# A change to a kernel

A Trainium2 kernel in Tile for eight cores. Each change is traced through the code before it is run; then its result is given, and at the end why.

## The inputs

From the reference program:

~~~python
D_MODEL = 1024
BATCH = 1
SEQ = 1024
DEPTH = 1
POOL_GROUPS = 4
POOL_WINDOWS = (2, 4, 8, 16)
POOL_GROUP_W = 128
POOL_W = POOL_GROUPS * POOL_GROUP_W
POOL_OUT_GROUP_W = D_MODEL // POOL_GROUPS
ATTN_HEADS = 16
HEAD_DIM = 64
ATTN_W = ATTN_HEADS * HEAD_DIM
Q_BLOCK = 128
N_BRANCH = 2
IN_W = POOL_W + 3 * ATTN_W + ATTN_HEADS + N_BRANCH * D_MODEL
PEER_HEADS = 8
N_KEYS = 128
N_EXPERTS = N_KEYS * N_KEYS
PEER_HALF = 128
PEER_KEY_DIM = 2 * PEER_HALF
PEER_TOPK = 16
TOK_CHUNK = 128
N_MOD = 6
EPS = 1e-6
NEG_INF = -1e30
kernel_name = "hybrid_pool_fox_peer_adaln_block"
_drawn_inputs = setup_float32
def setup_float32(seed: int = 0) -> dict:
    key = jax.random.key(0)
    ks = jax.random.split(key, 20)
    nrm = jax.random.normal
    d = D_MODEL
    x = nrm(ks[0], (BATCH, SEQ, d), jnp.float32)
    c = nrm(ks[1], (BATCH, d), jnp.float32)
    w_mod = nrm(ks[2], (DEPTH, d, N_MOD * d), jnp.float32) * (0.5 * d ** -0.5)
    b_mod = nrm(ks[3], (DEPTH, N_MOD * d), jnp.float32) * 0.02
    norm1_g = 1.0 + 0.02 * nrm(ks[4], (DEPTH, d), jnp.float32)
    w_in = nrm(ks[5], (DEPTH, d, IN_W), jnp.float32) * d ** -0.5
    b_f = jax.random.uniform(ks[6], (DEPTH, ATTN_HEADS), jnp.float32, 1.0, 4.0)
    w_pool = nrm(ks[7], (DEPTH, POOL_GROUPS, POOL_GROUP_W, POOL_OUT_GROUP_W), jnp.float32) * POOL_GROUP_W ** -0.5
    pool_scale = 1.0 + 0.02 * nrm(ks[8], (DEPTH, d), jnp.float32)
    w_out = nrm(ks[9], (DEPTH, d, d), jnp.float32) * d ** -0.5
    norm2_g = 1.0 + 0.02 * nrm(ks[10], (DEPTH, d), jnp.float32)
    peer_w_query = nrm(ks[11], (DEPTH, d, PEER_HEADS * PEER_KEY_DIM), jnp.float32) * d ** -0.5
    peer_sub_keys = nrm(ks[12], (DEPTH, PEER_HEADS, 2, N_KEYS, PEER_HALF), jnp.float32) * PEER_HALF ** -0.5
    peer_u = nrm(ks[13], (DEPTH, N_EXPERTS, d), jnp.float32) * d ** -0.5
    peer_v = nrm(ks[14], (DEPTH, N_EXPERTS, d), jnp.float32) * PEER_HEADS ** -0.5
    final_g = 1.0 + 0.02 * nrm(ks[15], (d,), jnp.float32)
    return {"x": x, "c": c, "w_mod": w_mod, "b_mod": b_mod, "norm1_g": norm1_g,
            "w_in": w_in, "b_f": b_f, "w_pool": w_pool, "pool_scale": pool_scale,
            "w_out": w_out, "norm2_g": norm2_g, "peer_w_query": peer_w_query,
            "peer_sub_keys": peer_sub_keys, "peer_u": peer_u, "peer_v": peer_v,
            "final_g": final_g}
def setup_float32(seed=0):
    import zlib
    import numpy as np
    out = dict(_drawn_inputs(seed))
    spreads = {}
    factors = {'norm1_g': 5.014, 'pool_scale': 19.243, 'norm2_g': 31.448, 'final_g': 7.76}
    for name, (base, spread) in spreads.items():
        noise = np.random.default_rng([zlib.crc32(name.encode()), seed]).standard_normal(out[name].shape)
        drawn = base * np.exp(spread * noise) if base else spread * noise
        out[name] = __import__('jax').numpy.asarray(drawn.astype(out[name].dtype))
    for name, factor in factors.items():
        out[name] = (out[name] * factor).astype(out[name].dtype)
    return out
def setup_inputs():
    return {k: jnp.asarray(v).astype(jnp.bfloat16) for k, v in setup_float32(0).items()}
~~~

## The kernel

This version passes the check below. Parts that the changes do not touch are left out, as marked.

~~~python
import numpy as np
import ml_dtypes
import concourse.bass as bass
from concourse import mybir
from concourse.kernels.custom_comms import mesh
ALL = ("core_a", "core_b", "hbm")
G = [list(range(8))]
F32 = mybir.dt.float32
BF = mybir.dt.bfloat16
U32 = mybir.dt.uint32
AF = mybir.ActivationFunctionType
OP = mybir.AluOpType
AX = mybir.AxisListType
K = 1024
def input_shard_spec():
    return {
        "w_mod": (None, ALL, None),
        "c": (None, ALL),
        "b_f": (None, ALL),
        "w_pool": (None, ("core_a", "core_b"), None, "hbm"),
        "pool_scale": (None, ALL),
        "peer_u": (None, ALL, None),
        "peer_v": (None, ALL, None),
    }
def _tables():
    bf = ml_dtypes.bfloat16
    ident = np.eye(128, dtype=np.float32).astype(bf)
    tri = np.where(np.arange(128)[None, :] <= np.arange(128)[:, None], 0.0, -1e30).astype(bf)
    iota = np.broadcast_to(np.arange(128, dtype=np.float32), (128, 128)).astype(bf)
    ones = np.ones((128, 128), dtype=bf)
    triu = (np.arange(128)[:, None] <= np.arange(128)[None, :]).astype(np.float32).astype(bf)
    cst = np.concatenate([ident, tri, iota, ones, triu], axis=1)
    fsel = np.zeros((128, 1), dtype=np.float32)
    fsel[32] = fsel[96] = -1.0
# ... lines 35 to 45 left out
def kernel(tc, ins, outs):
    nc = tc.nc
    V, S, P, T, SY = nc.vector, nc.scalar, nc.gpsimd, nc.tensor, nc.sync
# ... lines 49 to 52 left out
    with tc.sbuf_pool(name="arena", bufs=1) as pool, tc.psum_pool(name="ps", bufs=1) as psp:
        def at(off_k, shape, dt, name, bufs=1):
            return pool.tile(shape, dt, name=name, tag=name, offset=int(off_k * K), bufs=bufs)
        misc = [192 * K]
        def keep(shape, dt, name):
            n = int(np.prod(shape[1:])) * mybir.dt.size(dt)
            o = misc[0]
            misc[0] += (n + 31) // 32 * 32
            return pool.tile(shape, dt, name=name, tag=name, offset=o, bufs=1)
        def psa(shape, dt, name):
            return psp.tile(shape, dt, name=name, tag="a", bufs=4)
        def psb(shape, dt, name):
            return psp.tile(shape, dt, name=name, tag="b", bufs=2)
# ... lines 66 to 70 left out
        ident, tri, iota = cst[:, 0:128], cst[:, 128:256], cst[:, 256:384]
        ones, triu = cst[:, 384:512], cst[:, 512:640]
        S.dma_start(out=ident, in_=cst_d[:, 0:128])
        wm = at(48, [128, 2048], BF, "wm")
        wm2 = at(20, [128, 4096], BF, "wm2")
# ... lines 76 to 87 left out
        def xload(*ii):
            for i in ii:
                SY.dma_start(out=xa[:, i, :], in_=xsrc[:, i, :])
# ... lines 91 to 95 left out
        vraw2 = at(62.5, [17, 128], BF, "vraw2")
        def vload(t, o, nm, n):
            S.dma_start(out=t[o:o + n, :], in_=ins[nm][0].rearrange("(k p) -> k p", p=128))
# ... lines 99 to 101 left out
        E = mybir.EngineType
        ms = tc.manual_schedule(engines={E.PE, E.Activation, E.DVE, E.Pool})
        ms.__enter__()
        warm = keep([128, 1], F32, "warm")
        S.activation(out=warm[:], in_=epsT[:], func=AF.Sqrt)
        vload(vraw2, 0, "norm2_g", 8)
        vload(vraw2, 16, "pool_scale", 1)
        S.dma_start(out=vraw2[8:16, :], in_=ins["final_g"].rearrange("(k p) -> k p", p=128))
        S.dma_start(out=bfT[:], in_=ins["b_f"][0:1, :].broadcast_to([128, 2]))
        qz = [at(124.5, [128, 1024], BF, "qz0"), at(126.5, [128, 1024], BF, "qz1")]
        kz = [at(128.5, [128, 1024], BF, "kz0"), at(130.5, [128, 1024], BF, "kz1")]
        vz = at(132.5, [128, 8, 128], BF, "vz")
        lz = at(162.25, [128, 2, 2, 8, 128], BF, "lz")
# ... lines 115 to 118 left out
        for _ in range(8):
# ... lines 120 to 122 left out
        V.memset(qz[1][0:64], 0.0)
        def modpart(w, n, nm):
            mps = psa([128, n], F32, "mps" + nm)
            for e in range(n):
                T.matmul(mps[:, e:e + 1], lhsT=w[:, e * 128:(e + 1) * 128], rhs=cT[:], start=True, stop=True)
            msend = keep([128, n], F32, "msend" + nm)
            msi = V.tensor_copy(out=msend[:], in_=mps[:])
            every = at(145 + int(nm), [128, 8, n], F32, "mev" + nm)
            mesh.tile_mesh_allgather_device(tc, every[:], msend[:], "R p f -> S p R f", replica_groups=G)
            return msi, every
        mod = keep([128, 48], F32, "mod")
        vecs = keep([128, 56], F32, "vecs")
        vecs2 = keep([128, 17], F32, "vecs2")
        def modsum(every, e0, n):
            m = mod[:, e0:e0 + n]
            V.tensor_reduce(out=m, in_=every[:].rearrange("p r f -> p f r"), axis=AX.X, op=OP.add)
            V.tensor_tensor(out=m, in0=m, in1=vecs[:, 8 + e0:8 + e0 + n], op=OP.add)
# ... lines 140 to 142 left out
        P.memset(qz[1][0:1], 1.0)
        P.memset(qz[1][32:33], 1.0)
        sh1, sc1, gt1 = mod[:, 0:8], mod[:, 8:16], mod[:, 16:24]
        sh2, sc2, gt2 = mod[:, 24:32], mod[:, 32:40], mod[:, 40:48]
        fsel = keep([128, 1], F32, "fsel")
        band = at(145, [128, 4, 128], BF, "band")
        wpool = keep([128, 128], BF, "wpool")
        skr = at(56, [128, 16, 128], BF, "skr")
        urs = [pool.tile([128, 1024], BF, name="ur", tag="ur", offset=64 * K, bufs=8) for j in range(8)]
        usrc = ins["peer_u"][0].rearrange("(j p) d -> p j d", p=128)
        def wload(nm, base):
            SY.dma_start(out=wn[nm][:], in_=wi[:, :, bass.ds(base, 128)])
        with tc.issue_after(msi.ins):
# ... lines 156 to 158 left out
            wload("u", (pid // 2) * 128)
            SY.dma_start(out=wm2[:], in_=ins["w_mod"][0, :, 2048:6144])
            SY.dma_start(out=fsel[:], in_=fsel_d[:, :])
            SY.dma_start(out=band[:], in_=band_d[bass.ds(pid, 1), :, :, :].rearrange("o p n f -> (o p) n f"))
            wload("ga", pid * 128 + 3600)
            wload("gb", pid * 128 + 4624)
            SY.dma_start(out=wpool[:], in_=ins["w_pool"][0, 0])
            SY.dma_start(out=cst[:, 128:640], in_=cst_d[:, 128:640])
        def late_loads():
            for t in [skr] + urs:
                V.memset((t[0:1, 0, 0:1] if len(t.shape) == 3 else t[0:1, 0:1]), 0.0)
            SY.dma_start(out=skr[:], in_=ins["peer_sub_keys"][0].rearrange("h s n c -> n (h s) c"))
            for j in range(8):
                SY.dma_start(out=urs[j][:], in_=ins["peer_u"][0, j * 128:(j + 1) * 128, :])
        ss = keep([128, 8], F32, "ss")
        rs_ = keep([128, 8], F32, "rs_")
        rsb = keep([128, 2, 8], BF, "rsb")
        rB = at(28, [128, 1024], F32, "rB")
        hA = at(32, [128, 8, 1024], BF, "hA")
        def xtr(i, e):
            t = (psb if i in (4, 5) else psa)([128, 8, 128], BF, "xps")
            for k in range(8):
                T.transpose(t[:, k, :], xa[:, i, k * 128:(k + 1) * 128], ident)
            (S.copy if e == "S" else V.tensor_copy)(out=hA[:, :, i * 128:(i + 1) * 128], in_=t[:])
        def tr2(t, q, k, src):
            for g in range(2):
                hs = slice(64 * g, 64 * g + 64)
                T.transpose(t[:, g, q, k, :], src[hs, :], ident[hs, hs])
        def xtr2(i0, e0, e1):
            t = psb([128, 2, 2, 8, 64], BF, "xps2")
            for q in range(2):
                for k in range(8):
                    tr2(t, q, k, xa[:, i0 + q, k * 128:(k + 1) * 128])
            for q, e in enumerate((e0, e1)):
                o = hA[:, :, (i0 + q) * 128:(i0 + q + 1) * 128].rearrange("p k (g e) -> p g k e", g=2)
                (S.copy if e == "S" else V.tensor_copy)(out=o, in_=t[:, :, q])
        def jkt():
            return at(184, [128, 1024], BF, "jk", bufs=2)
        def gram(i):
            t = psb([128, 128], F32, "gram")
            for k in range(8):
                h = hA[:, k, i * 128:(i + 1) * 128]
                T.matmul(t[:], lhsT=h, rhs=h, start=(k == 0), stop=(k == 7))
            V.scalar_tensor_tensor(out=jkt()[:, 0:128], in0=t[:], scalar=1.0, in1=ident, op0=OP.mult, op1=OP.mult,
                                   accum_out=ss[:, i:i + 1])
        def square(i, e):
            if e == "S":
                S.activation(out=jkt()[:], in_=xa[:, i, :], func=AF.Square, accum_out=ss[:, i:i + 1])
            else:
                V.scalar_tensor_tensor(out=jkt()[:], in0=xa[:, i, :], scalar=1.0, in1=xa[:, i, :], op0=OP.mult,
                                       op1=OP.mult, accum_out=ss[:, i:i + 1])
        def rsq(out, in_):
            S.activation(out=out, in_=in_, func=AF.Sqrt, bias=epsT[0:out.shape[0]], scale=1.0 / 1024)
            V.reciprocal(out=out, in_=out)
        def rstd(hf):
            hs = slice(4 * hf, 4 * hf + 4)
            rsq(rs_[:, hs], ss[:, hs])
            V.tensor_copy(out=rsb[:, 0, hs], in_=rs_[:, hs])
            V.tensor_tensor(out=rsb[:, 1, hs], in0=rs_[:, hs], in1=rsb[:, 0, hs], op=OP.subtract)
        def rbc(hf):
            t = psa([128, 512], F32, "rbp")
            for i in range(4):
                for s_ in range(2):
                    T.matmul(t[:, i * 128:(i + 1) * 128],
                             lhsT=rsb[:, s_, 4 * hf + i:4 * hf + i + 1].broadcast_to([128, 128]), rhs=ident,
                             start=(s_ == 0), stop=(s_ == 1))
            S.copy(out=rB[:, hf * 512:(hf + 1) * 512], in_=t[:])
        xtr(0, "V")
        xtr(1, "S")
        vps = psb([128, 74], BF, "vps")
        T.transpose(vps[:, 0:56], vraw[:], ident[0:56, 0:56])
        V.tensor_copy(out=vecs[:], in_=vps[:, 0:56])
        xtr(2, "S")
        gram(0)
        gram(1)
        modsum(every1, 0, 16)
        g1s = keep([128, 8], F32, "g1s")
        V.scalar_tensor_tensor(out=g1s[:], in0=sc1, scalar=1.0, in1=vecs[:, 0:8], op0=OP.add, op1=OP.mult)
        sh1b = keep([128, 2, 8], BF, "sh1b")
        V.tensor_copy(out=sh1b[:, 0], in_=sh1)
        V.tensor_tensor(out=sh1b[:, 1], in0=sh1, in1=sh1b[:, 0], op=OP.subtract)
        def wscale(nm, eng, k0=0, k1=8):
            n = wn[nm].shape[2]
            eng.tensor_tensor(out=wz[nm][:, k0:k1], in0=wn[nm][:, k0:k1],
                              in1=g1s[:, k0:k1].unsqueeze(2).broadcast_to([128, k1 - k0, n]), op=OP.mult)
        def wscale3(nm):
            for k in range(8):
                o, i_, g = wz[nm][:, k], wn[nm][:, k], g1s[:, k:k + 1]
                if k < 4:
                    V.tensor_scalar(out=o, in0=i_, scalar1=g, scalar2=None, op0=OP.mult)
                elif k < 6:
                    S.activation(out=o, in_=i_, func=AF.Copy, scale=g)
            wscale(nm, P, 6, 8)
        wscale3("v")
        vB = keep([128, 130], F32, "vB")
        bqp = keep([128, 3], F32, "bqp")
        def vbias():
            t = psa([128, 130], F32, "vbp")
            for k in range(8):
                for s_ in range(2):
                    T.matmul(t[:], lhsT=sh1b[:, s_, k:k + 1].broadcast_to([128, 128]), rhs=wn["v"][:, k, :],
                             start=(k == 0 and s_ == 0), stop=(k == 7 and s_ == 1))
            V.tensor_copy(out=vB[:], in_=t[:])
            V.tensor_tensor(out=vB[:, 128:130], in0=vB[:, 128:130], in1=bfT[:], op=OP.add)
        def cbias(n, nm, c):
            t = psa([128, 1], F32, "cbp")
            for k in range(8):
                for s_ in range(2):
                    T.matmul(t[:], lhsT=wn[nm][:, k, :], rhs=sh1b[:, s_, k:k + 1],
                             start=(k == 0 and s_ == 0), stop=(k == 7 and s_ == 1))
            V.tensor_scalar(out=bqp[:, n:n + 1], in0=t[:], scalar1=c, scalar2=None, op0=OP.mult)
        ps05 = keep([128, 1], F32, "ps05")
        def zmm(w, hf, name):
            t = psa([128, 512], F32, name)
            for k in range(8):
                T.matmul(t[:], lhsT=w[:, k, 0:128], rhs=hA[:, k, hf * 512:(hf + 1) * 512],
                         start=(k == 0), stop=(k == 7))
            return t
        def tk(ap, hf):
            return ap[:, hf * 512:(hf + 1) * 512]
        pl = at(48, [128, 1024], BF, "pl")
        yaG = at(52, [128, 1024], F32, "yaG")
        tgb = at(149.25, [128, 1024], BF, "tgb")
        zvt = at(176, [128, 8, 130], F32, "zvt")
        zvp = {}
        def zv_mm(i0, n):
            t = psa([128, 3, 130], F32, "zv")
            for i in range(n):
                for k in range(8):
                    T.matmul(t[:, i, :], lhsT=hA[:, k, (i0 + i) * 128:(i0 + i + 1) * 128], rhs=wz["v"][:, k, :],
                             start=(k == 0), stop=(k == 7))
                zvp[i0 + i] = t[:, i, :]
        def zv_out(i0, n):
            for i in range(i0, i0 + n):
                V.scalar_tensor_tensor(out=zvt[:, i, :], in0=zvp[i], scalar=rs_[:, i:i + 1], in1=vB[:],
                                       op0=OP.mult, op1=OP.add)
        def vcopy(hf):
            hs = slice(4 * hf, 4 * hf + 4)
            P.tensor_copy(out=vz[:, hs, :], in_=zvt[:, hs, 0:128])
        def zu_mm(t, tiles):
            for i in tiles:
                for k in range(8):
                    T.matmul(t[:, i % 4, :], lhsT=hA[:, k, i * 128:(i + 1) * 128], rhs=wz["u"][:, k, :],
                             start=(k == 0), stop=(k == 7))
        def zu_hi(hf, t):
            for i in range(4):
                j = 4 * hf + i
                S.activation(out=ut[:, 0, j, :], in_=t[:, i, :], func=AF.Copy, scale=rs_[:, j:j + 1])
        def zu_lo(hf, t):
            for i in range(4):
                j = 4 * hf + i
                V.scalar_tensor_tensor(out=ut[:, 1, j, :], in0=t[:, i, :], scalar=rs_[:, j:j + 1], in1=ut[:, 0, j, :],
                                       op0=OP.mult, op1=OP.subtract)
        zqp = {}
        def zq_mm(hf):
            zqp[hf] = zmm(wz["q"], hf, "zq")
        def zq_out(hf):
            t = zqp[hf]
            z = at(16, [128, 512], F32, "zt", bufs=2)
            V.scalar_tensor_tensor(out=z[:], in0=t[:], scalar=0.125, in1=tk(rB, hf), op0=OP.mult, op1=OP.mult)
            for a in range(2):
                hs = slice(64 * a, 64 * a + 64)
                S.activation(out=tk(qz[a][hs], hf), in_=z[hs], func=AF.Identity, bias=bqp[hs, 0:1])
        def zk_mm(hf):
            zqp[2 + hf] = zmm(wz["k"], hf, "zk")
        def zk_out(hf):
            t = zqp[2 + hf]
            V.tensor_tensor(out=tk(kz[0][0:64], hf), in0=t[0:64], in1=tk(rB[0:64], hf), op=OP.mult)
            V.tensor_tensor(out=tk(kz[1][64:128], hf), in0=t[64:128], in1=tk(rB[64:128], hf), op=OP.mult)
        def pooling(hf):
            t = psa([128, 4, 128], F32, "pool")
            for i in range(4 * hf, 4 * hf + 4):
                if i:
                    terms = [(0, i, 0, 128), (1, i, 0, 128), (0, i - 1, 1, 16), (1, i - 1, 1, 16)]
                else:
                    terms = [(0, 0, 2, 128), (0, 0, 3, 128), (1, 0, 2, 128)]
                for n, (s_, ti, b, w) in enumerate(terms):
                    T.matmul(t[:, i % 4, 0:w], lhsT=ut[:, s_, ti, :], rhs=band[:, b, 0:w], start=(n == 0),
                             stop=(n == len(terms) - 1))
            (S.copy if hf else V.tensor_copy)(out=tk(pl, hf), in_=t[:].rearrange("p i t -> p (i t)"))
        fx = keep([128, 2, 8, 2], F32, "fx")
        fb = keep([128, 2, 2, 8, 2], BF, "fb")
        def forget0():
            zf = zvt[:, :, 128:130]
            S.activation(out=fx[:, 0], in_=zf, func=AF.Softplus, scale=-1.0)
        def forget1():
            for a in range(2):
                V.tensor_tensor_scan(out=fx[:, 1, :, a], data0=ones[:, 0:8], data1=fx[:, 0, :, a], initial=0.0,
                                     op0=OP.mult, op1=OP.add)
            V.tensor_tensor(out=fx[:, 1], in0=fx[:, 1], in1=fx[:, 0], op=OP.subtract)
            V.tensor_copy(out=fb[:, 0], in_=fx[:])
            V.tensor_tensor(out=fb[:, 1], in0=fx[:], in1=fb[:, 0], op=OP.subtract)
            for s_ in range(2):
                for a in range(2):
                    c0 = 64 * (1 - a)
                    for c1 in (c0, c0 + 32):
                        V.tensor_copy(out=lz[:, s_, :, :, c1], in_=fb[:, s_, :, :, a])
        fps, fhi = [], at(172, [128, 1024], BF, "fhi")
        def frows_mm():
            fps.append(psb([128, 1024], F32, "fps"))
            for i in range(8):
                for n, (s_, kd) in enumerate(((0, 0), (0, 1), (1, 0), (1, 1))):
                    T.matmul(fps[0][:, i * 128:(i + 1) * 128], lhsT=lz[:, s_, kd, i, :], rhs=(ones if kd else triu),
                             start=(n == 0), stop=(n == 3))
        def frows_hi():
            for hf in range(2):
                S.copy(out=tk(fhi, hf), in_=tk(fps[0], hf))
        def frows_kz():
            for hf in range(2):
                for a in range(2):
                    hs = slice(64 - 64 * a, 128 - 64 * a)
                    V.scalar_tensor_tensor(out=tk(kz[a][hs], hf), in0=tk(fhi[hs], hf), scalar=fsel[hs, 0:1],
                                           in1=tk(fps[0][hs], hf), op0=OP.mult, op1=OP.add)
        def gate_out(n, hf, t):
            z = at(16, [128, 512], F32, "zt", bufs=2)
            V.tensor_tensor(out=z[:], in0=t[:], in1=tk(rB, hf), op=OP.mult)
            c = 1 if n == "ga" else 2
            S.activation(out=tk((yaG if n == "ga" else tgb)[:], hf), in_=z[:], func=AF.Tanh, scale=0.5,
                         bias=bqp[:, c:c + 1])
        def gate(n, hf):
            gate_out(n, hf, zmm(wz[n], hf, "z" + n))
        def yap(hf):
            cs = slice(hf * 512, (hf + 1) * 512)
            t2 = psa([128, 512], F32, "yap")
            T.matmul(t2[:], lhsT=wpool[:], rhs=pl[:, cs], start=True, stop=True)
            t2s = at(141 + 2 * hf, [128, 512], F32, "t2s%d" % hf)
            S.activation(out=t2s[:], in_=t2[:], func=AF.Copy, scale=ps05[:])
            V.scalar_tensor_tensor(out=yaG[:, cs], in0=yaG[:, cs], scalar=1.0, in1=t2s[:], op0=OP.add, op1=OP.mult)
        gram(2)
        vbias()
        xtr(3, "V")
        zv_mm(0, 3)
        wscale3("q")
        gram(3)
        zv_mm(3, 1)
        rstd(0)
        zv_out(0, 4)
        vcopy(0)
        zq_mm(0)
        rbc(0)
        wscale3("k")
        square(4, "S")
        cbias(0, "q", 0.125)
        zq_out(0)
        xtr2(4, "V", "V")
        square(5, "V")
        zk_mm(0)
        zk_out(0)
        square(6, "S")
        square(7, "V")
        xtr2(6, "S", "S")
        wscale("u", P)
        rstd(1)
        S.activation(out=warm[:], in_=rs_[:, 7:8], func=AF.Softplus, scale=0.0)
        zv_mm(4, 2)
        zv_out(4, 2)
        zv_mm(6, 2)
        zv_out(6, 2)
        forget0()
        zq_mm(1)
        rbc(1)
        zq_out(1)
        vcopy(1)
        vps2 = psa([128, 18], BF, "vps2")
        T.transpose(vps2[:, 0:17], vraw2[:], ident[0:17, 0:17])
        V.tensor_copy(out=vecs2[:, 0:16], in_=vps2[:, 0:16])
        V.tensor_scalar(out=ps05[:], in0=vps2[:, 16:17], scalar1=0.5, scalar2=None, op0=OP.mult)
        zk_mm(1)
        msi2, every2 = modpart(wm2, 32, "2")
        late_loads()
        forget1()
        zk_out(1)
        for n, nm in enumerate(("ga", "gb")):
            wz[nm] = at(2 * n, [128, 8, 128], BF, "wz" + nm)
            wscale(nm, P)
        xT = keep([128, 8, 128], BF, "xT")
        P.tensor_copy(out=xT[:], in_=hA[:, :, bass.ds(pid * 128, 128)])
        zu0 = psa([128, 4, 128], F32, "zu")
        zu_mm(zu0, range(4))
        frows_mm()
        frows_hi()
        S.activation(out=warm[:], in_=warm[:], func=AF.Exp, scale=0.0)
        cbias(1, "ga", 0.5)
        cbias(2, "gb", 0.5)
        frows_kz()
        zu_hi(0, zu0)
        wout = at(176, [128, 8, 1024], BF, "wout")
        SY.dma_start(out=wout[:], in_=ins["w_out"][0].rearrange("(k p) e -> p k e", p=128))
        wqs = []
        for c4 in range(4):
            wqs.append(at(80 + 8 * c4, [128, 2, 2048], BF, "wq%d" % c4))
            SY.dma_start(out=wqs[c4][:],
                         in_=ins["peer_w_query"][0, c4 * 256:(c4 + 1) * 256, :].rearrange("(k p) e -> p k e", p=128))
        urs += [at(112 + 2 * j if j < 6 else 48 + 2 * j, [128, 1024], BF, "ur%d" % (j + 8)) for j in range(8)]
        for j in range(8, 16):
            SY.dma_start(out=urs[j][:], in_=usrc[:, j, :])
        ysend = at(50, [128, 8, 128], BF, "ysend")
        units = [(i, a) for i in range(7, -1, -1) for a in range(2)]
        pend, ybs = [], {}
        sps_, st_, p_, ptp_, pt_ = {}, {}, {}, {}, {}
        def s_mm(n):
            i, a = units[n]
            L = (i + 1) * 128
            D = L - 128
            sps = sps_[n] = psb([128, 1024], F32, "sps")
            for o in range(0, D, 512):
                w = min(512, D - o)
                T.matmul(sps[:, o:o + w], lhsT=qz[a][:, D:L], rhs=kz[a][:, o:o + w], start=True, stop=True)
            T.matmul(sps[:, D:L], lhsT=qz[a][:, D:L], rhs=kz[a][:, D:L], start=True, stop=False)
            T.matmul(sps[:, D:L], lhsT=ident, rhs=tri, start=False, stop=True)
        def s_max(n):
            L = (units[n][0] + 1) * 128
            st = st_[n] = pool.tile([128, 4], F32, name="st", tag="st", offset=(174 * K), bufs=6)
            V.tensor_reduce(out=st[:, 0:1], in_=sps_[n][:, 0:L], axis=AX.X, op=OP.max, negate=True)
        def s_exp(n):
            L = (units[n][0] + 1) * 128
            p = p_[n] = at(162.25, [128, 1024], BF, "p", bufs=4)
            S.activation(out=p[:, 0:L], in_=sps_[n][:, 0:L], func=AF.Exp, bias=st_[n][:, 0:1],
                         accum_out=st_[n][:, 1:2])
        def s_norm(n):
            L = (units[n][0] + 1) * 128
            st, p = st_[n], p_[n]
            V.reciprocal(out=st[:, 2:3], in_=st[:, 1:2])
            P.tensor_scalar(out=p[:, 0:L], in0=p[:, 0:L], scalar1=st[:, 2:3], scalar2=0.5, op0=OP.mult, op1=OP.mult)
        def p_tr(n):
            i, a = units[n]
            ptp = psa([128, 8, 128], BF, "ptp")
            for j in range(i + 1):
                T.transpose(ptp[:, j, :], p_[n][:, j * 128:(j + 1) * 128], ident)
            pt = pt_[n] = at(154.25, [128, 8, 128], BF, "pt", bufs=4)
            (V.tensor_copy if a else S.copy)(out=pt[:, 0:i + 1, :], in_=ptp[:, 0:i + 1, :])
        def p_v(n):
            i = units[n][0]
            ybs[i] = psa([128, 128], F32, "ybp")
            for j in range(i + 1):
                for a in range(2):
                    hs = slice(64 * a, 64 * a + 64)
                    T.matmul(ybs[i][hs, :], lhsT=vz[:, j, hs], rhs=pt_[n - 1 + a][:, j, :], start=(j == 0), stop=(j == i))
        def y_out(i):
            cs = slice(i * 128, i * 128 + 128)
            yt = at(151.25, [128, 128], F32, "yt", bufs=2)
            V.scalar_tensor_tensor(out=yt[:], in0=tgb[:, cs], scalar=1.0, in1=ybs[i][:], op0=OP.add, op1=OP.mult)
            P.tensor_tensor(out=ysend[:, i, :], in0=yaG[:, cs], in1=yt[:], op=OP.add)
        gz = {}
        def gate_mm(nm, hf, k0):
            if k0 == 0:
                gz[nm] = psa([128, 512], F32, "z" + nm)
            for k in range(k0, k0 + 2):
                T.matmul(gz[nm][:], lhsT=wz[nm][:, k, 0:128], rhs=hA[:, k, hf * 512:(hf + 1) * 512], start=(k == 0),
                         stop=(k == 7))
            if k0 == 6:
                gate_out(nm, hf, gz[nm])
        zu1 = []
        def zu1_mm(i0):
            if i0 == 0:
                zu1.append(psa([128, 4, 128], F32, "zu"))
            zu_mm(zu1[0], range(4 + i0, 6 + i0))
            if i0 == 2:
                zu_hi(1, zu1[0])
        work = [lambda: zu_lo(0, zu0)] + [lambda i0=i0: zu1_mm(i0) for i0 in (0, 2)]
        work += [lambda: gate_mm("ga", 1, 0), lambda: zu_lo(1, zu1[0])]
        work += [lambda k0=k0: gate_mm("ga", 1, k0) for k0 in range(2, 8, 2)] + [lambda: pooling(1)]
        work += [lambda k0=k0: gate_mm("gb", 1, k0) for k0 in range(0, 8, 2)] + [lambda: yap(1), lambda: pooling(0)]
        work += [lambda nm=nm, k0=k0: gate_mm(nm, 0, k0) for nm in ("ga", "gb") for k0 in range(0, 8, 2)]
        work.append(lambda: yap(0))
        tps = {}
        g2s = keep([128, 8], F32, "g2s")
        def sk_mm():
            tps["sk"] = psb([128, 2, 2, 8, 64], BF, "tps")
            for b in range(16):
                tr2(tps["sk"], b // 8, b % 8, skr[:, b, :])
        def sk_out():
            skT = tps["skT"] = at(128.5, [128, 16, 128], BF, "skT")
            for q in range(2):
                V.tensor_copy(out=skT[:, 8 * q:8 * q + 8, :].rearrange("p b (g e) -> p g b e", g=2), in_=tps["sk"][:, :, q])
        def u_mm(j0, pair=False):
            if pair:
                t = [psa([128, 2, 8, 64], BF, "tpg") for g in range(2)]
            else:
                tb = psb([128, 2, 2, 8, 64], BF, "tpu")
                t = [tb[:, g] for g in range(2)]
            tps[j0] = t
            for q in range(2):
                for k in range(8):
                    for g in range(2):
                        hs = slice(64 * g, 64 * g + 64)
                        T.transpose(t[g][:, q, k, :], urs[j0 + q][hs, k * 128:(k + 1) * 128], ident[hs, hs])
        def u_out(j0, engs, gs=(0, 1)):
            o = UT[:, j0:j0 + 2].rearrange("p q k (g e) -> p g q k e", g=2)
            for g in gs:
                {"S": S.copy, "V": V.tensor_copy}[engs[g]](out=o[:, g], in_=tps[j0][g][:, :])
        def utrans(j0, engs):
            u_mm(j0)
            u_out(j0, engs)
        N = len(units)
        for n in range(N + 6):
            if n < N:
                s_mm(n)
                s_max(n)
                s_exp(n)
            if 1 <= n <= N:
                s_norm(n - 1)
            if n >= 6 and units[n - 6][1] == 1:
                y_out(units[n - 6][0])
            for _ in range(2):
                if work:
                    work.pop(0)()
            if 3 <= n < N + 3:
                p_tr(n - 3)
            if 5 <= n < N + 5 and units[n - 5][1] == 1:
                p_v(n - 5)
            if n == 13:
                modsum(every2, 16, 32)
                V.scalar_tensor_tensor(out=g2s[:], in0=sc2, scalar=1.0, in1=vecs2[:, 0:8], op0=OP.add, op1=OP.mult)
            if n == 16:
                sk_mm()
                S.activation(out=warm[:], in_=p_[N - 1][:, 0:1], func=AF.Sqrt, scale=0.0, bias=epsT[:])
        yrecv = keep([128, 8, 128], BF, "yrecv")
        mesh.tile_mesh_alltoall_device(tc, yrecv[:], ysend[:], replica_groups=G)
        UT = at(0, [128, 16, 8, 128], BF, "UT")
        sk_out()
        skT = tps["skT"]
        utrans(0, "SS")
        u_mm(4, True)
        wps = psa([128, 512], F32, "wps2")
        for _ in range(4):
            T.matmul(wps[:], lhsT=ident, rhs=wout[:, 7, 0:512], start=True, stop=True)
        utrans(2, "VV")
        x1 = keep([128, 8, 128], F32, "x1")
        sq2 = at(48, [128, 8, 128], BF, "sqn2")
        xg = at(52, [128, 8, 128], F32, "xg")
        for m in range(8):
            t = psa([128, 128], F32, "prj")
            for r in range(8):
                T.matmul(t[:], lhsT=wout[:, r, m * 128:(m + 1) * 128],
                         rhs=yrecv[:, r, :], start=(r == 0), stop=(r == 7))
            V.scalar_tensor_tensor(out=x1[:, m, :], in0=t[:], scalar=gt1[:, m:m + 1], in1=xT[:, m, :],
                                   op0=OP.mult, op1=OP.add)
            S.activation(out=sq2[:, m, :], in_=x1[:, m, :], func=AF.Square)
            S.activation(out=xg[:, m, :], in_=x1[:, m, :], func=AF.Copy, scale=g2s[:, m:m + 1])
        ssp = psa([128, 128], F32, "n2ss")
        for k in range(8):
            T.matmul(ssp[:], lhsT=ones, rhs=sq2[:, k, :], start=(k == 0), stop=(k == 7))
        u_mm(6)
        u_mm(8)
        u_mm(10, True)
        u_out(4, "VV")
        rr2 = keep([128, 128], F32, "rr2")
        S.activation(out=rr2[:], in_=ssp[:], func=AF.Sqrt, bias=epsT[:], scale=1.0 / 1024)
        V.reciprocal(out=rr2[:], in_=rr2[:])
        h2T = keep([128, 2, 8, 64], BF, "h2T")
        for kh in range(4):
            ks = slice(2 * kh, 2 * kh + 2)
            V.tensor_tensor(out=xg[:, ks, :], in0=xg[:, ks, :], in1=rr2[:].unsqueeze(1).broadcast_to([128, 2, 128]),
                            op=OP.mult)
        for k in range(8):
            o, i_ = h2T[:, :, k, :], xg[:, k, :].rearrange("p (h t) -> p h t", h=2)
            if k < 5:
                S.activation(out=o, in_=i_, func=AF.Identity, bias=sh2[:, k:k + 1])
            else:
                V.tensor_scalar(out=o, in0=i_, scalar1=sh2[:, k:k + 1], scalar2=None, op0=OP.add)
        u_out(8, "VV")
        u_out(6, "SS")
# ... lines 622 to 627 left out
        def qmm(b):
            t = psa([128, 4, 128], F32, "qp")
            for m in range(4):
                hp = b * 4 + m
                for k in range(8):
                    T.matmul(t[:, m, :], lhsT=wqs[k // 2][:, k % 2, hp * 128:(hp + 1) * 128], rhs=h2T[:, :, k, :],
                             start=(k == 0), stop=(k == 7))
            S.copy(out=qpT[:, b * 4:b * 4 + 4, :], in_=t[:])
        def smm(b):
            t = psa([128, 4, 128], F32, "scp")
            for m in range(4):
                hp = b * 4 + m
                T.matmul(t[:, m, :], lhsT=qpT[:, hp, :], rhs=skT[:, hp, :], start=True, stop=True)
            S.copy(out=sc[:, b * 4:b * 4 + 4, :], in_=t[:])
        for b in range(4):
            qmm(b)
# ... lines 644 to 649 left out
            if b in (1, 2):
                u_out(10 + 2 * b, "VV")
        S.activation(out=warm[:], in_=qpT[:, 15, 0:1], func=AF.Gelu, scale=0.0)
        smm(3)
        ic16 = keep([128, 16, 16], BF, "ic16")
        P.tensor_copy(out=ic16[:], in_=iota[:, 0:16].unsqueeze(2).broadcast_to([128, 16, 16]))
        io8 = at(176, [128, 128, 8], BF, "io8")
        P.tensor_copy(out=io8[:], in_=iota.unsqueeze(2).broadcast_to([128, 128, 8]))
        ms.__exit__(None, None, None)
        Vt = at(32, [128, 16, 1024], BF, "Vt")
        for q in range(4):
# ... lines 661 to 664 left out
        NEG = -3.0e38
        for hp in range(16):
            wk = at(168, [128, 128], F32, "wk", bufs=2)
            V.max(out=v16[:, hp, 0:8], in_=sc[:, hp, :])
            V.max_index(out=i16[:, hp, 0:8], in_max=v16[:, hp, 0:8], in_values=sc[:, hp, :])
# ... lines 670 to 673 left out
        V.tensor_copy(out=ib[:], in_=i16[:])
        ibv = ib[:].rearrange("p (h s) r -> p h s r", s=2)
        ibx = []
        for s_ in range(2):
            t = at(80 + 4 * s_, [128, 8, 16, 16], BF, "ibx%d" % s_)
            S.copy(out=t[:], in_=ibv[:, :, s_, :].unsqueeze(3).broadcast_to([128, 8, 16, 16]))
            ibx.append(t)
        vv = v16[:].rearrange("p (h s) r -> p h s r", s=2)
        s1, s2 = vv[:, :, 0, :], vv[:, :, 1, :]
        cd = at(188.5, [128, 8, 80], F32, "cd")
        V.tensor_tensor(out=cd[:, :, 0:64].rearrange("p h (a b) -> p h a b", a=8),
                        in0=s1[:, :, 0:8].unsqueeze(3).broadcast_to([128, 8, 8, 8]),
                        in1=s2[:, :, 0:8].unsqueeze(2).broadcast_to([128, 8, 8, 8]), op=OP.add)
        V.tensor_tensor(out=cd[:, :, 64:72], in0=s1[:, :, 0:1].broadcast_to([128, 8, 8]), in1=s2[:, :, 8:16], op=OP.add)
        V.tensor_tensor(out=cd[:, :, 72:80], in0=s2[:, :, 0:1].broadcast_to([128, 8, 8]), in1=s1[:, :, 8:16], op=OP.add)
        gv = at(191, [128, 8, 16], F32, "gv")
        gi = at(191.5, [128, 8, 16], U32, "gi")
        for h in range(8):
            wk = at(169, [128, 80], F32, "wk2", bufs=2)
            V.max(out=gv[:, h, 0:8], in_=cd[:, h, :])
            V.max_index(out=gi[:, h, 0:8], in_max=gv[:, h, 0:8], in_values=cd[:, h, :])
# ... lines 695 to 698 left out
        V.tensor_tensor(out=gm[:], in0=gv[:], in1=gv[:, :, 0:1].broadcast_to([128, 8, 16]), op=OP.subtract)
        S.activation(out=gm[:], in_=gm[:], func=AF.Exp)
        gs = keep([128, 8], F32, "gs")
        V.tensor_reduce(out=gs[:], in_=gm[:], axis=AX.X, op=OP.add)
        V.reciprocal(out=gs[:], in_=gs[:])
        gb16 = at(166.5, [128, 128], BF, "gb16")
        V.tensor_tensor(out=gb16[:].rearrange("p (h k) -> p h k", h=8), in0=gm[:],
                        in1=gs[:].unsqueeze(2).broadcast_to([128, 8, 16]), op=OP.mult)
        gif = gi[:].rearrange("p h k -> p (h k)")
        aI = at(160.5, [128, 128], U32, "aI")
        V.tensor_single_scalar(out=aI[:], in_=gif, scalar=3, op=OP.logical_shift_right)
        bI = at(161, [128, 128], U32, "bI")
        V.tensor_single_scalar(out=bI[:], in_=gif, scalar=7, op=OP.bitwise_and)
        pos = at(161.5, [128, 128], F32, "pos")
        V.tensor_copy(out=pos[:], in_=gif)
        m0 = at(162, [128, 128], F32, "m0")
        V.tensor_scalar(out=m0[:], in0=pos[:], scalar1=64.0, scalar2=None, op0=OP.is_lt)
        m2 = at(162.5, [128, 128], F32, "m2")
        V.tensor_scalar(out=m2[:], in0=pos[:], scalar1=72.0, scalar2=None, op0=OP.is_ge)
        af = at(163, [128, 128], F32, "af")
        V.tensor_tensor(out=af[:], in0=aI[:], in1=m0[:], op=OP.mult)
        t1 = at(163.5, [128, 128], F32, "t1")
        V.scalar_tensor_tensor(out=t1[:], in0=pos[:], scalar=-64.0, in1=m2[:], op0=OP.add, op1=OP.mult)
        ab = at(164, [128, 128], BF, "ab")
        V.tensor_tensor(out=ab[:], in0=af[:], in1=t1[:], op=OP.add)
        bf_ = at(164.25, [128, 128], F32, "bf_")
        V.tensor_tensor(out=bf_[:], in0=bI[:], in1=m0[:], op=OP.mult)
        V.tensor_tensor(out=m0[:], in0=m0[:], in1=m2[:], op=OP.add)
        V.tensor_scalar(out=m0[:], in0=m0[:], scalar1=-1.0, scalar2=1.0, op0=OP.mult, op1=OP.add)
        V.scalar_tensor_tensor(out=t1[:], in0=pos[:], scalar=-56.0, in1=m0[:], op0=OP.add, op1=OP.mult)
        bb = at(164.75, [128, 128], BF, "bb")
        V.tensor_tensor(out=bb[:], in0=bf_[:], in1=t1[:], op=OP.add)
        rank = []
        for s_, rk in ((0, ab), (1, bb)):
            eq = at(168 + 4 * s_, [128, 8, 16, 16], BF, "eq%d" % s_)
            V.tensor_tensor(out=eq[:],
                            in0=rk[:].rearrange("p (h k) -> p h k", h=8).unsqueeze(2).broadcast_to([128, 8, 16, 16]),
                            in1=ic16[:].unsqueeze(1).broadcast_to([128, 8, 16, 16]), op=OP.is_equal)
            V.tensor_tensor(out=eq[:], in0=eq[:], in1=ibx[s_][:], op=OP.mult)
            for w in (8, 4, 2):
                V.tensor_tensor(out=eq[:, :, 0:w, :], in0=eq[:, :, 0:w, :], in1=eq[:, :, w:2 * w, :], op=OP.add)
            iib = at(166 + 0.25 * s_, [128, 8, 16], BF, "iib%d" % s_)
            V.tensor_tensor(out=iib[:], in0=eq[:, :, 0, :], in1=eq[:, :, 1, :], op=OP.add)
            rank.append(iib)
        trp = psa([128, 3, 128], BF, "trp")
# ... lines 744 to 747 left out
        V.tensor_copy(out=prT[:], in_=trp[:])
        wrecv = []
        for hf in range(2):
# ... lines 751 to 753 left out
                def bc(n):
                    return prT[:, n, tk0:tk0 + 8].unsqueeze(1).broadcast_to([128, 128, 8])
# ... lines 756 to 771 left out
        for hf in range(2):
# ... lines 773 to 779 left out
        def bk(ap, n):
            return ap.unsqueeze(2).broadcast_to([128, 8, n])
        for hf in range(2):
# ... lines 783 to 810 left out
            def f0():
                if pi < len(pieces) - 1:
                    V.tensor_reduce(out=x2[:], in_=ro[:].rearrange("p r m t -> p m t r"), axis=AX.X, op=OP.add)
                    acc = x2
                else:
                    acc = psa([128, 8, n], F32, "rsum")
                    for r in range(8):
                        T.matmul(acc[:], lhsT=ident, rhs=ro[:, r], start=(r == 0), stop=(r == 7))
                V.tensor_tensor(out=x2[:], in0=acc[:], in1=bk(gt2, n), op=OP.mult)
                V.tensor_tensor(out=x2[:], in0=x2[:], in1=x1[:, :, t0:t0 + n], op=OP.add)
                S.activation(out=sq[:], in_=x2[:], func=AF.Square)
                V.tensor_tensor(out=xf[:], in0=x2[:], in1=bk(fg, n), op=OP.mult)
# ... lines 823 to 835 left out
            def f2():
                mesh.tile_mesh_allgather_device(tc, fa_[0:n], fo[0:n], "R p f -> S p R f", replica_groups=G)
                SY.dma_start(out=outs[0][0].rearrange("(r p) d -> p r d", p=128)[t0:t0 + n], in_=fa_[0:n])
            return f0, f1, f2
        S.activation(out=warm[:], in_=act[:, 15, 1, 7, 63:64], func=AF.Sqrt, scale=0.0, bias=epsT[:])
# ... lines 841 to 850 left out
~~~

## The check

Each version is built for the chip and then run in the instruction-level simulator with its race detector on. The run must end, and the outputs must be finite and agree with the reference within bounds. A version can fail by a data race, a semaphore race, a deadlock, NaN or inf, wrong values, a read of memory that it has not written, or a refusal by the build. The simulator fills memory that was never written with NaN and refuses most reads of bytes that still belong to an earlier tile. Tile gives a tile its slot at its first write; tiles of one tag take their slots in the order in which the code first writes them, while other ready work may be reordered; a deadlock over slots is found when the kernel is built.

## Change 1, to the kernel above

~~~diff
--- before.py
+++ after.py
@@ -312,19 +312,20 @@
         zqp = {}
         def zq_mm(hf):
             zqp[hf] = zmm(wz["q"], hf, "zq")
-        def zq_out(hf):
-            t = zqp[hf]
-            z = at(16, [128, 512], F32, "zt", bufs=2)
-            V.scalar_tensor_tensor(out=z[:], in0=t[:], scalar=0.125, in1=tk(rB, hf), op0=OP.mult, op1=OP.mult)
-            for a in range(2):
-                hs = slice(64 * a, 64 * a + 64)
-                S.activation(out=tk(qz[a][hs], hf), in_=z[hs], func=AF.Identity, bias=bqp[hs, 0:1])
+        zts = {}
+        def zq_out(hf, part=2):
+            if part != 1:
+                z = zts[hf] = at(16, [128, 512], F32, "zt", bufs=2)
+                V.scalar_tensor_tensor(out=z[:], in0=zqp[hf][:], scalar=0.125, in1=tk(rB, hf), op0=OP.mult, op1=OP.mult)
+            if part != 0:
+                for a in range(2):
+                    hs = slice(64 * a, 64 * a + 64)
+                    S.activation(out=tk(qz[a][hs], hf), in_=zts[hf][hs], func=AF.Identity, bias=bqp[hs, 0:1])
         def zk_mm(hf):
             zqp[2 + hf] = zmm(wz["k"], hf, "zk")
-        def zk_out(hf):
-            t = zqp[2 + hf]
-            V.tensor_tensor(out=tk(kz[0][0:64], hf), in0=t[0:64], in1=tk(rB[0:64], hf), op=OP.mult)
-            V.tensor_tensor(out=tk(kz[1][64:128], hf), in0=t[64:128], in1=tk(rB[64:128], hf), op=OP.mult)
+        def zk_out(hf, a):
+            hs = slice(64 * a, 64 * a + 64)
+            V.tensor_tensor(out=tk(kz[a][hs], hf), in0=zqp[2 + hf][hs], in1=tk(rB[hs], hf), op=OP.mult)
         def pooling(hf):
             t = psa([128, 4, 128], F32, "pool")
             for i in range(4 * hf, 4 * hf + 4):
@@ -355,20 +356,18 @@
                         V.tensor_copy(out=lz[:, s_, :, :, c1], in_=fb[:, s_, :, :, a])
         fps, fhi = [], at(172, [128, 1024], BF, "fhi")
         def frows_mm():
-            fps.append(psb([128, 1024], F32, "fps"))
-            for i in range(8):
-                for n, (s_, kd) in enumerate(((0, 0), (0, 1), (1, 0), (1, 1))):
-                    T.matmul(fps[0][:, i * 128:(i + 1) * 128], lhsT=lz[:, s_, kd, i, :], rhs=(ones if kd else triu),
-                             start=(n == 0), stop=(n == 3))
-        def frows_hi():
             for hf in range(2):
-                S.copy(out=tk(fhi, hf), in_=tk(fps[0], hf))
-        def frows_kz():
-            for hf in range(2):
-                for a in range(2):
-                    hs = slice(64 - 64 * a, 128 - 64 * a)
-                    V.scalar_tensor_tensor(out=tk(kz[a][hs], hf), in0=tk(fhi[hs], hf), scalar=fsel[hs, 0:1],
-                                           in1=tk(fps[0][hs], hf), op0=OP.mult, op1=OP.add)
+                fps.append(psb([128, 512], F32, "fps"))
+                for i in range(4):
+                    for n, (s_, kd) in enumerate(((0, 0), (0, 1), (1, 0), (1, 1))):
+                        T.matmul(fps[hf][:, i * 128:(i + 1) * 128], lhsT=lz[:, s_, kd, 4 * hf + i, :],
+                                 rhs=(ones if kd else triu), start=(n == 0), stop=(n == 3))
+        def frows_hi(hf):
+            S.copy(out=tk(fhi, hf), in_=fps[hf][:])
+        def frows_kz(hf, a):
+            hs = slice(64 - 64 * a, 128 - 64 * a)
+            V.scalar_tensor_tensor(out=tk(kz[a][hs], hf), in0=tk(fhi[hs], hf), scalar=fsel[hs, 0:1],
+                                   in1=fps[hf][hs], op0=OP.mult, op1=OP.add)
         def gate_out(n, hf, t):
             z = at(16, [128, 512], F32, "zt", bufs=2)
             V.tensor_tensor(out=z[:], in0=t[:], in1=tk(rB, hf), op=OP.mult)
@@ -392,56 +391,69 @@
         gram(3)
         zv_mm(3, 1)
         rstd(0)
+        wscale3("k")
         zv_out(0, 4)
         vcopy(0)
+        square(4, "S")
         zq_mm(0)
         rbc(0)
-        wscale3("k")
-        square(4, "S")
+        square(5, "V")
+        xtr2(4, "V", "V")
+        square(6, "S")
+        xtr2(6, "S", "S")
+        square(7, "V")
+        zk_mm(0)
+        zk_out(0, 0)
+        rstd(1)
+        wscale("u", P)
+        S.activation(out=warm[:], in_=rs_[:, 7:8], func=AF.Softplus, scale=0.0)
+        zk_out(0, 1)
         cbias(0, "q", 0.125)
-        zq_out(0)
-        xtr2(4, "V", "V")
-        square(5, "V")
-        zk_mm(0)
-        zk_out(0)
-        square(6, "S")
-        square(7, "V")
-        xtr2(6, "S", "S")
-        wscale("u", P)
-        rstd(1)
-        S.activation(out=warm[:], in_=rs_[:, 7:8], func=AF.Softplus, scale=0.0)
         zv_mm(4, 2)
+        zv_mm(6, 2)
         zv_out(4, 2)
-        zv_mm(6, 2)
         zv_out(6, 2)
         forget0()
+        S.activation(out=warm[:], in_=fx[:, 0, 7, 0:1], func=AF.Exp, scale=0.0)
+        zq_out(0)
+        vcopy(1)
         zq_mm(1)
         rbc(1)
-        zq_out(1)
-        vcopy(1)
-        vps2 = psa([128, 18], BF, "vps2")
-        T.transpose(vps2[:, 0:17], vraw2[:], ident[0:17, 0:17])
-        V.tensor_copy(out=vecs2[:, 0:16], in_=vps2[:, 0:16])
-        V.tensor_scalar(out=ps05[:], in0=vps2[:, 16:17], scalar1=0.5, scalar2=None, op0=OP.mult)
+        forget1()
+        zq_out(1, 0)
+        frows_mm()
+        frows_hi(0)
+        zq_out(1, 1)
+        frows_kz(0, 0)
+        frows_kz(0, 1)
+        frows_hi(1)
+        frows_kz(1, 0)
         zk_mm(1)
-        msi2, every2 = modpart(wm2, 32, "2")
-        late_loads()
-        forget1()
-        zk_out(1)
+        zk_out(1, 0)
+        frows_kz(1, 1)
+        zk_out(1, 1)
         for n, nm in enumerate(("ga", "gb")):
             wz[nm] = at(2 * n, [128, 8, 128], BF, "wz" + nm)
             wscale(nm, P)
         xT = keep([128, 8, 128], BF, "xT")
         P.tensor_copy(out=xT[:], in_=hA[:, :, bass.ds(pid * 128, 128)])
         zu0 = psa([128, 4, 128], F32, "zu")
-        zu_mm(zu0, range(4))
-        frows_mm()
-        frows_hi()
-        S.activation(out=warm[:], in_=warm[:], func=AF.Exp, scale=0.0)
-        cbias(1, "ga", 0.5)
-        cbias(2, "gb", 0.5)
-        frows_kz()
-        zu_hi(0, zu0)
+        zu_mm(zu0, range(1))
+        def early(n):
+            if n == 0:
+                every2.append(modpart(wm2, 32, "2")[1])
+                late_loads()
+                zu_mm(zu0, range(1, 3))
+            elif n == 1:
+                vps2 = psa([128, 18], BF, "vps2")
+                T.transpose(vps2[:, 0:17], vraw2[:], ident[0:17, 0:17])
+                V.tensor_copy(out=vecs2[:, 0:16], in_=vps2[:, 0:16])
+                V.tensor_scalar(out=ps05[:], in0=vps2[:, 16:17], scalar1=0.5, scalar2=None, op0=OP.mult)
+                cbias(1, "ga", 0.5)
+                cbias(2, "gb", 0.5)
+                zu_mm(zu0, range(3, 4))
+                zu_hi(0, zu0)
+        every2 = []
         wout = at(176, [128, 8, 1024], BF, "wout")
         SY.dma_start(out=wout[:], in_=ins["w_out"][0].rearrange("(k p) e -> p k e", p=128))
         wqs = []
@@ -556,11 +568,13 @@
                 s_mm(n)
                 s_max(n)
                 s_exp(n)
+            if n < 2:
+                early(n)
             if 1 <= n <= N:
                 s_norm(n - 1)
             if n >= 6 and units[n - 6][1] == 1:
                 y_out(units[n - 6][0])
-            for _ in range(2):
+            for _ in range(2 if n else 0):
                 if work:
                     work.pop(0)()
             if 3 <= n < N + 3:
@@ -568,7 +582,7 @@
             if 5 <= n < N + 5 and units[n - 5][1] == 1:
                 p_v(n - 5)
             if n == 13:
-                modsum(every2, 16, 32)
+                modsum(every2[0], 16, 32)
                 V.scalar_tensor_tensor(out=g2s[:], in0=sc2, scalar=1.0, in1=vecs2[:, 0:8], op0=OP.add, op1=OP.mult)
             if n == 16:
                 sk_mm()
~~~

### Trace

1. Hunks in order.
 - `zq_out(hf, part=2)` splits into a V half writing `zt` (16K, two slots) and an S half writing `qz`; `zts` carries the tile.
 - `zk_out(hf, a)` does one 64-partition half of `kz[a]` per call.
 - `frows_mm` makes two `[128, 512]` F32 `fps` tiles (tag "b") in place of one `[128, 1024]`; `frows_hi` and `frows_kz` take `hf`, and `a`.
 - The middle section is reordered; `zq_out(0)` moves behind `zv_mm(6, 2)`, and `late_loads`, `modpart(wm2…)`, `vps2`, the gate `cbias` calls and most of `zu_mm` move into `early(0)` and `early(1)`; `every2` becomes a list.
 - The attention loop calls `early(n)` for n < 2 and pops work by `range(2 if n else 0)`; `modsum` reads `every2[0]`.

2. `zq_out` split. `zq_out(0)` has part=2, so both conditions hold. `zq_out(1, 0)` fills `zts[1]` before `zq_out(1, 1)` reads it. `zt` has two slots, and the next user is `gate_out`, after both S reads. Its bias `bqp[:, 0:1]` is written by `cbias(0, "q", 0.125)`, ahead of `zq_out(0)`. The operands are the same V and S forms on SBUF and PSUM; this hunk closes.

3. `zk_out` and `frows_kz`. `zk_out(hf, 0)` writes `kz[0][0:64]`, and `zk_out(hf, 1)` writes `kz[1][64:128]`. `frows_kz(hf, 0)` has hs = 64:128 and writes `kz[0][64:128]`; a = 1 writes `kz[1][0:64]`. All eight calls appear: (0,0), (0,1), (1,0), (1,1) for each function. Every half is written before `s_mm(0)`.

4. `fps`. In `frows_mm`, hf = 0 takes lz tiles 0..3 and hf = 1 tiles 4..7, each accumulating four matmuls into 128 columns, 2 KiB per tile, one bank. Both "b" slots become live. Does `s_mm(0)` then wait for ever? Slot 0 is released by `frows_hi(0)`, `frows_kz(0, 0)` and `frows_kz(0, 1)`, all written before `s_mm(0)` and none needing a later matmul. No cycle is formed.

5. Tag "a", four slots. Around the reorder: zq0, rbp, zk0, cbp, zv(4,2), zv(6,2). zq0 stays open until `zq_out(0)`, which V reaches only after both `zv_out` calls. Would zv(4,2) need zq0's slot? In a strict rotation it would, and V and PE would lock. The unchanged tail answers: `u_mm(4, True)` holds two "a" tiles across eight `prj` tiles until `u_out(4, "VV")`, so allocation takes whichever slot is free. rbp, zk0 and cbp all have readers written ahead of the zv tiles. Three slots circulate, which suffices.

6. `early`. n = 0: `modpart` appends to `every2` before `every2[0]` at n = 13. n = 1: `ps05` is written here, and its first reader is `yap(1)`; `vecs2` is first read at n = 13. `vraw2` at 62.5K is now read after the trace has issued the load into `urs[15]` at 48 + 14 = 62K. The transpose in `early(1)` needs nothing from that DMA, so a wait for `vraw2`'s release can end. `zu0`: tiles 0, then 1..2, then 3, then `zu_hi(0, zu0)`, then `zu_lo(0, zu0)` from the work list at n = 1. `ut[:, 0]` is thus written before `zu_lo` reads it.

7. Pops. The loop gives none at n = 0 and two at each later n. Is any consumer fixed to an n that assumed the old pace? The work list by index: 0 zu_lo(0); 1, 2 zu1_mm; 3 ga k0=0; 4 zu_lo(1); 5, 6, 7 ga k0=2,4,6; 8 pooling(1); 9..12 gb k0=0,2,4,6; 13 yap(1); 14 pooling(0); then gates of half 0 and finally yap(0).
 Before: n pops items 2n and 2n+1, so 12 and 13 fall at n = 6.
 After: n pops 2n−2 and 2n−1, so n = 1 gives 0 and 1, n = 4 gives 6 and 7, and 12 and 13 fall at n = 7.

8. The consumer is `y_out(units[n - 6][0])` when `units[n - 6][1] == 1`. At n = 7, `units[1]` is (7, 1), so `y_out(7)` is called. In the body it precedes `for _ in range(2 if n else 0)`. So at n = 7 the order is `y_out(7)`, then gb k0=6 with `gate_out("gb", 1, …)`, then `yap(1)`.

9. `y_out(7)` has cs = 896:1024 and reads `in0=tgb[:, cs]`. Who wrote those bytes? `tgb` is `at(149.25, …)` and its only printed writer is `gate_out` with n = "gb". The half-1 call is item 12, emitted after the read; the half-0 call is later still. No earlier line writes any byte of `tgb`, and the tile object is created after the left-out preparatory lines. Tile tracks dependencies in code order, so the later Tanh is ordered behind this read as a write after read. The queue on V being manually scheduled also keeps the read ahead in its place.

10. `yaG[:, cs]` in the same `y_out(7)`: item 7 wrote the tanh gate at n = 4, but `yap(1)`, which turns it into (gate+1)·t2s, comes after. That operand alone would be finite but wrong. Next, `y_out(6)` at n = 9 falls after `yap(1)`. For half 0, item 23 `yap(0)` pops at n = 12, and `y_out(3)` comes at n = 15, so only block 7 is hit.

11. Weighing: the `tgb` read before its first write is fixed by code order and certain on every schedule; the wrong `yaG` value is met in the following P instruction. The slot questions of steps 4 to 6 closed. How the builder treats a tile read before it has a slot is not shown; a refusal or stall there is a lesser chance. The forecast is a read of memory never written, in `y_out(7)`.

Verdict before the run: it reads memory that it has not written, or goes out of bounds (chance of passing: 4 in 100).

### Result

The version read memory that it had not written, or went out of bounds.

~~~text
concourse.bass_interp.WorkerFailure: Worker process crashed during simulation: 1 (exit code 1), 2 (exit code 1), 4 (exit code 1), 5 (exit code 1), 6 (exit code 1), 7 (exit code 1)
Worker 1 raised RuntimeError: Attempt to read data for sbuf tensor tgb_306 (id: 65) accessed memory that's uninitialized
(The other workers' errors are in this exception's `raised`, and on stderr.)
~~~

## Trying a fix

Step 9 found it: `tgb_306` in the message is `tgb`, read by `y_out(7)`. Items 0 to 13 must pop before `y_out(7)`; four pops at n = 1 restore that. Besides, `late_loads`, now traced after `urs +=`, zeroes an element in each of `urs[8]` to `urs[15]` after its load; `urs[:8]` mends it.

~~~diff
--- before.py
+++ after.py
@@ -166,5 +166,5 @@
             SY.dma_start(out=cst[:, 128:640], in_=cst_d[:, 128:640])
         def late_loads():
-            for t in [skr] + urs:
+            for t in [skr] + urs[:8]:
                 V.memset((t[0:1, 0, 0:1] if len(t.shape) == 3 else t[0:1, 0:1]), 0.0)
             SY.dma_start(out=skr[:], in_=ins["peer_sub_keys"][0].rearrange("h s n c -> n (h s) c"))
@@ -575,5 +575,5 @@
             if n >= 6 and units[n - 6][1] == 1:
                 y_out(units[n - 6][0])
-            for _ in range(2 if n else 0):
+            for _ in range(4 if n == 1 else 2 if n else 0):
                 if work:
                     work.pop(0)()
~~~

After iteration n, 2n + 2 items are popped, so `yap(1)`, item 13, runs at n = 6, ahead of `y_out(7)`. Iteration 0 stays free of work. At n = 1 the pops follow `zu_hi(0, zu0)`; `zu1` and `zga` need two "a" slots, and `zu_lo(0)` frees `zu0` first. The shorter memset list only removes waits. What remains is an overlap with a left-out tile placement that the early failure hid. Chance of passing: 84 in 100.

The patched version passed the check.

The run confirms the pop count; it was not run on a chip. The patch cures the early read, giving up only the later pop pace from n = 1. The `urs[:8]` line was not tested alone. "After iteration n, 2n + 2 items are popped" holds from n = 1 until the list is empty; after iteration 0 none are. "only removes waits" is false: it also removes eight zero writes. The remaining risk named there guessed at left-out placements.

## Why change 1 failed

The work list is emitted by count, `y_out` at a fixed n, and Tile orders accesses as the code writes them. Before change 1, two pops in each trip put items 12 and 13 at n = 6, ahead of `y_out(7)`. A chip would be harmed (not run): V would use stale bytes and P would add an unfinished `yaG`, both reaching `ysend` and the all-to-all.

The trace in hindsight. The forecast was right, and by the right cause; steps 7 to 9 decided it. Step 10's second fault, `yaG` read before `yap(1)`, is real in the failing version and absent from the patched version, where `yap(1)`, item 13, falls at n = 6, and `yap(0)`, item 23, at n = 11. Step 11's doubt is settled: the build accepted the early read and the simulator refused it. The slot argument of step 5 rested on an inference from the tail, and step 6's `vraw2` wait on Tile's release; the patched version keeps both arrangements and ran through. Step 6 leaves out one effect, the `V.memset` calls on `urs[8]` to `urs[15]`. No run shown reached a comparison of outputs with those zeros in place, so whether they alone would break the bounds is not shown.

To carry over. When a change skips or delays pops of a work list that a loop drains by count, recompute the trip in which each item is emitted. Compare it, including the order inside that trip, with every consumer tied to a fixed trip number. When a call moves past a line that extends a list, recheck what the call does to the added elements.
